# A change to a kernel

A Trainium2 kernel in raw Bass. Each change is traced through the code before it is run; then its result is given, and at the end why.

## The inputs

From the reference program:

~~~python
D_MODEL = 1024
BATCH = 1
SEQ = 256
DEPTH = 1
DEC_BATCH = 8
DEC_SEQ = 8
PAST_LEN = 2048
PAGE_SIZE = 128
D_MIX = D_MODEL
CONV_W = D_MIX // 2
CONV_GROUPS = 8
CONV_K = 3
LRU_W = D_MIX - CONV_W
LRU_HEADS = 8
LRU_HEAD_DIM = LRU_W // LRU_HEADS
LRU_CONV_K = 4
LRU_C = 8.0
N_EXPERTS = 32
TOP_K = 4
D_FF = D_MODEL
SWIGLU_LIMIT = 7.0
SWIGLU_ALPHA = 1.702
MOE_BLOCK = 128
LN_EPS = 1e-5
RMS_EPS = 1e-6
DEEPNORM_ALPHA = (2.0 * DEPTH) ** 0.25
DEEPNORM_BETA = (8.0 * DEPTH) ** -0.25
IN_COLS = 3 * CONV_W + 2 * LRU_W
kernel_name = "hybrid_conv_rglru_moe_decoder_step"
~~~

The reference program's inputs, by name, type and shape:

~~~text
x_prompt: float32 [1, 256, 1024]
x_sample: float32 [8, 8, 1024]
state_conv_a: float32 [1, 8, 2, 512]
state_conv_b: float32 [1, 8, 3, 512]
state_lru_h: float32 [1, 8, 512]
w_in: float32 [1, 1024, 2560]
conv_a_w: float32 [1, 3, 512]
conv_b_w: float32 [1, 4, 512]
conv_b_b: float32 [1, 512]
lru_wa: float32 [1, 8, 64, 64]
lru_ba: float32 [1, 512]
lru_wi: float32 [1, 8, 64, 64]
lru_bi: float32 [1, 512]
lru_lambda: float32 [1, 512]
gn_a: float32 [1, 512]
gn_b: float32 [1, 512]
w_out: float32 [1, 1024, 1024]
ln1_g: float32 [1, 1024]
ln1_b: float32 [1, 1024]
router_w: float32 [1, 1024, 32]
router_b: float32 [1, 32]
exp_w_gate: float32 [1, 32, 1024, 1024]
exp_b_gate: float32 [1, 32, 1024]
exp_w_up: float32 [1, 32, 1024, 1024]
exp_b_up: float32 [1, 32, 1024]
exp_w_down: float32 [1, 32, 1024, 1024]
exp_b_down: float32 [1, 32, 1024]
ln2_g: float32 [1, 1024]
ln2_b: float32 [1, 1024]
~~~

## The kernel

This version passes the check below. Parts that the changes do not touch are left out, as marked.

~~~python
import math
from contextlib import ExitStack
import concourse.bass as bass
from concourse import mybir
P = 128
D = 1024
CH = D // P
SEQ = 256
NB, DS = 8, 8
T = SEQ + NB * DS
TILES = [(0, 128), (128, 128), (256, 64)]
CW = 512
CT = CW // P
HIST = 3
SEG = HIST + DS
S0 = HIST + SEQ
FW = S0 + NB * SEG
OW = FW - HIST
NE, TOPK = 32, 4
UT = 64
MAXU = NE + T * TOPK // UT
TABW = MAXU + 2
HALF = D // 2
SLOTW = 4 * D
NSLOT = 6
ALPHA = 2.0 ** 0.25
LIMIT, SWISH = 7.0, 1.702
LN_EPS, RMS_EPS = 1e-5, 1e-6
LRU_C = 8.0
GELU_A, GELU_B = 0.044715, math.sqrt(2.0 / math.pi)
ROW_WA, ROW_WB, ROW_CB, ROW_BA, ROW_BI, ROW_LAM, ROW_GA, ROW_GB = 0, 3, 7, 8, 9, 10, 11, 12
ROW_SA, ROW_SB, ROW_H0, ROWS = 13, 29, 53, 61
OUT_PA, OUT_PB, OUT_PH, OUT_SA, OUT_SB, OUT_SH, OUTS = 0, 2, 5, 6, 22, 46, 54
IN_GROUPS = [(3, 3), (4, 4), (2, 5), (0, 3), (1, 4)]
LRU_BANKS = [(4, 5), (6, 1), (0, 0)]
CONV_BANKS = [(2, 3), (4, 5), (0, 0)]
LOGIT_BANKS = [1, 7, 3]
SUM_BANKS = [(5, 6), (7, 4), (2, 2)]
PRIOR = [0, 0, 0, 3, 2, 2]
FIRST_BANKS = (4, 5, 6, 7)
NORM_ORDER = (0, 2, 1)
def hybrid_layer(nc, a):
    fp32, bf16 = mybir.dt.float32, mybir.dt.bfloat16
    i32, u32 = mybir.dt.int32, mybir.dt.uint32
    ALU, ACT, AX = mybir.AluOpType, mybir.ActivationFunctionType, mybir.AxisListType
    with ExitStack() as ctx:
        def sb(name, shape, dt=fp32):
            return ctx.enter_context(nc.sbuf_tensor(name, shape, dt))
        def sem(name):
            return ctx.enter_context(nc.semaphore(name))
# ... lines 51 to 79 left out
        AREA = 15600
        area = sb("area", [P, AREA])
        at = [0]
        def carve(parts, *dims):
            n = math.prod(dims)
            v = area[0:parts, at[0]:at[0] + n]
            at[0] += n
            assert at[0] <= AREA, at[0]
            return v if len(dims) == 1 else v.rearrange("p (a b) -> p a b", b=dims[1])
# ... lines 89 to 149 left out
        bank = [ctx.enter_context(nc.psum_tensor(f"bank{i}", [P, 512], fp32)) for i in range(8)]
        S = {n: sem(n) for n in (
# ... lines 152 to 162 left out
            "gate_done gate_free up_done up_free sig_done glu_ok hid_ok "
            "member_ok gathered rows_ok xu_psum xu_ok hu_psum hu_ok y_done y_ok "
            "gated_ok spread_psum spread_ok biased seeded combined "
            "ln2_centred ln2_var ln2_rstd ln2_norm out_dma dve_step act_step pool_step").split()}
# ... lines 167 to 176 left out
        def slot_src(s, e):
            m = experts[s // 2]
            rows = m[e, (s % 2) * HALF:(s % 2 + 1) * HALF, :] if isinstance(e, int) else \
                m[bass.ds(e, 1), (s % 2) * HALF:(s % 2 + 1) * HALF, :].rearrange("o k n -> (o k) n")
            return rows.rearrange("(p c) n -> p (c n)", p=P)
        def slot(s):
            return ring[:, s, :].rearrange("p (c n) -> p c n", n=D)
        def sum_bank(t, h_):
            b = bank[SUM_BANKS[t][h_]]
            return b[:, :] if t < 2 else b[UT * h_:UT * h_ + UT, :]
        def sample_cols(v_, j):
            w_ = v_[:, j, S0:OW]
            return bass.AP(tensor=w_.tensor, offset=w_.offset, ap=[w_.ap[0], (SEG, NB), (1, DS)])
        @block.sync
        def _(sp):
# ... lines 192 to 241 left out
            sp.wait_ge(S["tab_ok"], 1)
            def expert_load(e, before):
                used = sp.value_load(units_through[0:1, before], min_val=1, max_val=MAXU)
                for s in range(NSLOT):
                    sp.wait_ge(half_used[s // 2] if s % 2 == 0 else S[product_done[s // 2]], used)
                    sp.dma_start(ring[:, s, :], slot_src(s, e)).then_inc(slot_loaded[s], 16)
# ... lines 248 to 257 left out
        def _(pool):
            g = nc.gpsimd
            step = [0]
            def settle(ins):
                step[0] += 1
                ins.then_inc(S["pool_step"], 1)
                pool.wait_ge(S["pool_step"], step[0])
# ... lines 265 to 275 left out
            g.tensor_copy(iota_s[:, :], iota_i[:, 0:UT]).then_inc(S["consts_ok"], 1)
            g.tensor_scalar(unit_steps[:, :], iota_i[:, 1:T // UT], UT, None, ALU.mult).then_inc(S["consts_ok"], 1)
            pool.wait_ge(S["consts_ok"], 5)
            settle(g.iota(iota_i[:, 0:TABW], pattern=[[UT, TABW]], base=1, channel_multiplier=0))
# ... lines 280 to 292 left out
            def put(col, n, src):
                return g.tensor_copy(states[:, :, col:col + n], src)
            def put_samples(j, col, n, src, first_col):
                return g.tensor_copy(
                    states[:, j, col:col + n * NB].rearrange("p (b k) -> p b k", k=n),
                    src.rearrange("p (b s) -> p b s", s=SEG)[:, :, first_col:first_col + n])
# ... lines 299 to 316 left out
        def _(act):
            s_ = nc.scalar
            step = [0]
            def settle(ins):
                step[0] += 1
                ins.then_inc(S["act_step"], 1)
                act.wait_ge(S["act_step"], step[0])
# ... lines 324 to 353 left out
            def gate_sigmoids(j):
                act.wait_ge(S["gates_psum"], j + 1)
                s_.activation(decay[:, j, :], bank[4][:, 0:OW], ACT.Sigmoid, bias=chan[:, j, ROW_BA:ROW_BA + 1])
                s_.activation(drive[:, j, :], bank[5][:, 0:OW], ACT.Sigmoid, bias=chan[:, j, ROW_BI:ROW_BI + 1])\
                    .then_inc(S["sig_ok"], 1)
# ... lines 359 to 392 left out
            def send_states():
                    act.wait_ge(S["states_psum"], 1)
                    s_.copy(states_out, bank[6][0:OUTS, :]).then_inc(S["states_sb"], 1)
                    act.wait_ge(S["states_sb"], 1)
                    for name, col, n in (("prompt_conv_a", OUT_PA, 2), ("prompt_conv_b", OUT_PB, 3),
                                         ("prompt_lru_h", OUT_PH, 1),
                                         ("sample_conv_a", OUT_SA, 16), ("sample_conv_b", OUT_SB, 24),
                                         ("sample_lru_h", OUT_SH, 8)):
                        dst = a[name][0]
                        if "conv" in name:
                            dst = dst.rearrange("b k c -> (b k) c")
                        act.dma_start(dst, states_out[col:col + n, :]).then_inc(S["states_dma"], 16)
            def x1t(t):
                act.wait_ge(S["x1t_psum"], NORM_ORDER.index(t) + 1)
                if t < 2:
                    for h_ in range(2):
                        last = s_.copy(xT[:, 4 * h_:4 * h_ + 4, t * P:(t + 1) * P],
                                       bank[((2, 3), (4, 5))[t][h_]][:, :].rearrange("p (c n) -> p c n", c=4))
                else:
                    last = s_.copy(xT[:, :, 2 * P:T], bank[0][:, :].rearrange("p (c n) -> p c n", c=CH))
                last.then_inc(S["x1t_act"], 1)
            def logit_parts(t):
                n = TILES[t][1]
                act.wait_ge(S["part_psum"], NORM_ORDER.index(t) + 1)
                if t < 2:
                    s_.copy(logit_part[:, t, :], bank[LOGIT_BANKS[t]][:, 0:n]).then_inc(S["part_ok"], 1)
                else:
                    s_.copy(logit_part[:, t, :].rearrange("p (a n) -> p a n", n=UT),
                            bank[LOGIT_BANKS[t]][:, 0:UT].unsqueeze(1).to_broadcast([P, 2, UT]))\
                        .then_inc(S["part_ok"], 1)
# ... lines 423 to 454 left out
            n_last = act.value_load(last_unit[0:1, 0:1], min_val=NE - 1, max_val=MAXU - 1)
            def unit(u, more_to_come):
                act.wait_ge(S["gate_free"], u + 1)
                s_.activation(sig, g_min, ACT.Sigmoid, scale=SWISH).then_inc(S["sig_done"], 1)
                if more_to_come:
                    act.wait_ge(S["gathered"], u + 2)
                    s_.copy(x_rows, bank[3][:, :]).then_inc(S["rows_ok"], 1)
                act.wait_ge(S["spread_psum"], u + 1)
                s_.copy(spread, bank[0][:, 0:T]).then_inc(S["spread_ok"], 1)
                act.wait_ge(S["hu_psum"], u + 1)
                s_.copy(hTu, bank[1][:, :]).then_inc(S["hu_ok"], 1)
                if more_to_come:
                    act.wait_ge(S["xu_psum"], u + 2)
                    s_.copy(xTu, bank[3][:, :]).then_inc(S["xu_ok"], 1)
                act.wait_ge(S["y_done"], u + 1)
                s_.copy(y_rows, bank[1][:, :]).then_inc(S["y_ok"], 1)
            with act.Fori(0, n_last) as u:
                unit(u, True)
            unit(n_last, False)
            for t, (t0, n) in enumerate(TILES):
                act.wait_ge(S["ln2_var"], t + 1)
                s_.activation(rstd[0:n, t:t + 1], rstd[0:n, t:t + 1], ACT.Sqrt).then_inc(S["ln2_rstd"], 1)
        @block.vector
        def _(dve):
            v = nc.vector
            step = [0]
            def settle(ins):
                step[0] += 1
                ins.then_inc(S["dve_step"], 1)
                dve.wait_ge(S["dve_step"], step[0])
# ... lines 485 to 508 left out
            dve.wait_ge(S["lam_exp"], 1)
            v.tensor_scalar(w, q, 1.0, None, ALU.add).then_inc(S["lam_w"], 1)
            dve.wait_ge(S["lam_w"], 1)
            settle(v.tensor_scalar(d, w, -1.0, None, ALU.add))
            settle(v.tensor_scalar(rec, d, 1e-30, None, ALU.max))
            settle(v.reciprocal(rec, rec))
            settle(v.tensor_tensor(rec, rec, q, ALU.mult))
            settle(v.tensor_scalar(extra, d, 0.0, None, ALU.is_equal))
            settle(v.tensor_tensor(extra, extra, q, ALU.mult))
            dve.wait_ge(S["lam_ln"], 1)
# ... lines 519 to 521 left out
            settle(v.tensor_tensor(res, res, extra, ALU.add))
            v.tensor_scalar(lam8[:, 0, :], res, -LRU_C, None, ALU.mult)
            v.tensor_scalar(lam8[:, 1, :], res, LRU_C, None, ALU.mult).then_inc(S["lam_ok"], 1)
            dve.wait_ge(S["hist_ok"], CT)
            dve.wait_ge(S["pads_ok"], 1)
# ... lines 527 to 551 left out
            def masked_v(j):
                dve.wait_ge(S["proj_done"], 3 * CT + j + 1)
                v.tensor_tensor(cv_pad[:, j, HIST:S0], bank[j][:, 0:SEQ], gate_c[:, j, 0:SEQ], ALU.mult)\
                    .then_inc(S["cv_ok"], 1)
                v.tensor_tensor(cv_pad[:, j, S0:FW].rearrange("p (b s) -> p b s", s=SEG)[:, :, HIST:SEG],
                                bank[j][:, SEQ:T].rearrange("p (b s) -> p b s", s=DS),
                                gate_c[:, j, SEQ:T].rearrange("p (b s) -> p b s", s=DS), ALU.mult)\
                    .then_inc(S["cv_ok"], 1)
# ... lines 560 to 588 left out
            def conv_a_tile(j):
                dve.wait_ge(S["cv_ok"], 2 * (j + 1))
                settle(v.tensor_scalar(conv_a[:, j, :], cv_pad[:, j, 1:1 + OW], chan[:, j, ROW_WA:ROW_WA + 1],
                                       None, ALU.mult))
                for k in range(1, 3):
                    last = v.scalar_tensor_tensor(conv_a[:, j, :], cv_pad[:, j, 1 + k:1 + k + OW],
                                                  chan[:, j, ROW_WA + k:ROW_WA + k + 1], conv_a[:, j, :],
                                                  ALU.mult, ALU.add)
                    if k == 1:
                        settle(last)
                last.then_inc(S["conv_ok"], 1)
            def gated_a(j):
                dve.wait_ge(S["proj_done"], 4 * CT + j + 1)
                dve.wait_ge(S["gained_ok"], j + 1)
                for dst, conv, s in ((mixT[:, j, :], conv_gained, "bank_dve"),
                                     (plain_a[:, j, 0:T], conv_a, "plain_ok")):
                    v.tensor_tensor(dst[:, 0:SEQ], bank[j][:, 0:SEQ], conv[:, j, 0:SEQ], ALU.mult)
                    v.tensor_tensor(dst[:, SEQ:T].rearrange("p (b s) -> p b s", s=DS),
                                    bank[j][:, SEQ:T].rearrange("p (b s) -> p b s", s=DS), sample_cols(conv, j),
                                    ALU.mult).then_inc(S[s], 1)
# ... lines 609 to 612 left out
            def inv_rms_in(col, s):
                for n, c0, c1 in ((P, col, col + 2), (UT, col + 2, col + 3)):
                    last = v.tensor_scalar(rms[0:n, c0:c1], bank[7][0:n, c0:c1], 1.0 / CW, RMS_EPS, ALU.mult, ALU.add)
                settle(last)
                v.reciprocal(rms[:, col:col + 2], rms[:, col:col + 2])
                v.reciprocal(rms[0:UT, col + 2:col + 3], rms[0:UT, col + 2:col + 3]).then_inc(S[s], 1)
# ... lines 619 to 626 left out
            def add_product(t, banks, col, s):
                n = TILES[t][1]
                for h_ in range(2):
                    src = banks[h_][0:n, :] if t < 2 else banks[h_][UT * h_:UT * h_ + UT, :]
                    last = v.scalar_tensor_tensor(x[0:n, t, h_ * 512:(h_ + 1) * 512], src,
                                                  rms[0:n, col + t:col + t + 1],
                                                  x[0:n, t, h_ * 512:(h_ + 1) * 512], ALU.mult, ALU.add)
                last.then_inc(S[s], 1)
# ... lines 635 to 643 left out
            def moments(halves, t, n, s):
                v.bn_stats(stats[0:n, t, 0:6], halves[0])
                settle(v.bn_stats(stats[0:n, t, 6:12], halves[1]))
                settle(v.bn_aggr(mean_var[0:n, t, :], stats[0:n, t, :].rearrange("p (a b) -> p a b", b=6)))
                settle(v.tensor_scalar(rstd[0:n, t:t + 1], mean_var[0:n, t, 1:2], LN_EPS, None, ALU.add))
                v.reciprocal(rstd[0:n, t:t + 1], rstd[0:n, t:t + 1]).then_inc(S[s], 1)
            def offset(t):
                v.scalar_tensor_tensor(shift[:, t:t + 1], mean_var[:, t, 0:1], -1.0, rstd[:, t:t + 1],
                                       ALU.mult, ALU.mult).then_inc(S["shift_ok"], 1)
            def affine(dst, t, n, centred, count, root, s, order):
                v.scalar_tensor_tensor(dst[0:n, t, :], dst[0:n, t, :], mean_var[0:n, t, 0:1], ln_g[0:n, :],
                                       ALU.subtract, ALU.mult).then_inc(S[centred], 1)
                dve.wait_ge(S[centred], count)
                dve.wait_ge(S[root], order.index(t) + 1)
                v.scalar_tensor_tensor(dst[0:n, t, :], dst[0:n, t, :], rstd[0:n, t:t + 1], ln_b[0:n, :],
                                       ALU.mult, ALU.add).then_inc(s, 1)
            dve.wait_ge(S["ln1_in"], 32)
            def residual(t):
                n, i = TILES[t][1], NORM_ORDER.index(t)
                dve.wait_ge(S["out_psum"], i + 1)
                dve.wait_ge(S["lru_left"], 3)
                add_product(t, [bank[i] for i in CONV_BANKS[t]], 3, "resid_ok")
                dve.wait_ge(S["resid_ok"], i + 1)
                moments([x[0:n, t, h_ * HALF:(h_ + 1) * HALF] for h_ in range(2)], t, n, "var_ok")
            def best_experts(t):
# ... lines 669 to 671 left out
                settle(v.max(top_v[0:n, t, :], logits[0:n, t, :]))
                v.tensor_scalar(gsum[0:n, t:t + 1], top_v[0:n, t, 0:1], -1.0, None, ALU.mult).then_inc(S["top_ok"], 1)
                settle(v.max_index(top_i[0:n, t, :].bitcast(u32), top_v[0:n, t, :], logits[0:n, t, :]))
                settle(v.tensor_copy(top_f[0:n, t, :], top_i[0:n, t, 0:TOPK].bitcast(u32)))
# ... lines 676 to 680 left out
            def normed_gates(t):
                n = P
                dve.wait_ge(S["exp_ok"], NORM_ORDER.index(t) + 1)
                settle(v.reciprocal(gsum[0:n, 3 + t:4 + t], gsum[0:n, 3 + t:4 + t]))
                settle(v.tensor_scalar(gates[0:n, t, :], gates[0:n, t, :], gsum[0:n, 3 + t:4 + t], None, ALU.mult))
            residual(0)
            dve.wait_ge(S["states_ok"], 1)
# ... lines 688 to 696 left out
            def members(dst, where, u):
                for t in range(3):
                    last = v.tensor_scalar(dst[:, t, :], iota_s[:, :], unit_base[:, u], where(t),
                                           ALU.add, ALU.is_equal)
                last.then_inc(S["member_ok"], 1)
            dve.wait_ge(S["rank_psum"], 1)
            rank = bank[6][:, 0:3 * NE].rearrange("p (t e) -> p t e", e=NE)
            settle(v.scalar_tensor_tensor(first_place[:, :], rank[:, :, 0], 1.0, chosen_f[:, :, 0], ALU.add, ALU.mult))
            members(first_member, lambda t: first_place[:, t:t + 1], slice(0, 1))
            counts = bank[6][:, 3 * NE:4 * NE]
            settle(v.tensor_tensor(more, counts.unsqueeze(2).to_broadcast([P, NE, T // UT - 1]),
# ... lines 708 to 710 left out
            v.tensor_copy(units_through[:, :], ends[0:1, 1:NE + 1])
            v.tensor_scalar(last_unit[:, :], ends[0:1, NE:NE + 1], -1.0, None, ALU.add)
            v.tensor_scalar(ended, ends[:, 1:NE + 1], part_1[:, 0:1], None, ALU.is_lt)
            settle(v.scalar_tensor_tensor(pos, ends[:, 0:NE].unsqueeze(1).to_broadcast([P, 3, NE]), float(UT),
                                          rank, ALU.mult, ALU.add))
            v.reduce_sum(expert_col, ended, AX.X).then_inc(S["expert_col_ok"], 1)
            settle(v.scalar_tensor_tensor(place, pos, 1.0, chosen_f, ALU.add, ALU.mult))
            def gated_members(src, e):
                for t in range(3):
                    last = v.tensor_scalar(gated[:, t, :].rearrange("p (h s) -> p h s", h=2),
                                           src[:, t, :].unsqueeze(1).to_broadcast([P, 2, UT]),
                                           gate_of[:, t, e], None, ALU.mult)
                last.then_inc(S["gated_ok"], 1)
            for t in range(3):
# ... lines 725 to 731 left out
            dve.wait_ge(S["expert_psum"], 1)
            v.tensor_scalar(unit_expert[:, :], bank[0][0:1, 0:TABW], float(NE - 1), None, ALU.min)\
                .then_inc(S["tab_ok"], 1)
            dve.wait_ge(S["tab_ok"], 1)
# ... lines 736 to 750 left out
            n_last = dve.value_load(last_unit[0:1, 0:1], min_val=NE - 1, max_val=MAXU - 1)
            def unit(u, then=None):
                dve.wait_ge(S["gate_done"], u + 1)
                v.tensor_scalar(g_min, bank[0][:, :], LIMIT, None, ALU.min).then_inc(S["gate_free"], 1)
                if then:
                    next_expert, next_unit = then
                    dve.wait_ge(S["gated_ok"], u + 1)
                    members(member, lambda t: place[:, t, next_expert], next_unit)
                dve.wait_ge(S["sig_done"], u + 1)
                v.tensor_tensor(g_min, g_min, sig, ALU.mult).then_inc(S["glu_ok"], 1)
                dve.wait_ge(S["up_done"], u + 1)
                v.tensor_scalar(up_clip, bank[1][:, :], LIMIT, -LIMIT, ALU.min, ALU.max).then_inc(S["up_free"], 1)
                dve.wait_ge(S["up_free"], u + 1)
                dve.wait_ge(S["glu_ok"], u + 1)
                v.scalar_tensor_tensor(hid, up_clip, 1.0, g_min, ALU.add, ALU.mult).then_inc(S["hid_ok"], 1)
                if then:
                    dve.wait_ge(S["gu_bias_used"], u + 1)
                    v.tensor_copy(bias_sel[:, :], four_ident[0:3 * NE, next_expert].to_broadcast([3 * NE, UT]))\
                        .then_inc(S["sel_ok"], 1)
                    dve.wait_ge(S["spread_psum"], u + 1)
                    dve.wait_ge(S["member_ok"], u + 2)
                    gated_members(member, next_expert)
# ... lines 773 to 778 left out
            with dve.Fori(0, n_last) as u:
                e = dve.value_load(unit_expert[0:1, bass.ds(u + 1, 1)], min_val=0, max_val=NE - 1)
                unit(u, (bass.ds(e, 1), bass.ds(u + 1, 1)))
            unit(n_last)
            dve.wait_ge(S["ln2_in"], 32)
            for t, (t0, n) in enumerate(TILES):
# ... lines 785 to 797 left out
        def _(pe):
# ... lines 799 to 809 left out
            def by_channel():
                pe.wait_ge(S["params_in"], 16 * 11)
                for j in range(CT):
                    last = nc.tensor.transpose(bank[3][:, j * 64:j * 64 + ROWS], params[:, j * P:(j + 1) * P],
                                               ident[0:ROWS, 0:ROWS])
                last.then_inc(S["chan_psum"], 1)
            def gate_products(j):
                pe.wait_ge(S["xc_ok"], j + 1)
                if j:
                    pe.wait_ge(S["sig_ok"], j)
                mm(bank[4][:, 0:OW], wa_bd[:, j, :], xc[:, j, :], start=True, stop=True)
                mm(bank[5][:, 0:OW], wi_bd[:, j, :], xc[:, j, :], start=True, stop=True)\
                    .then_inc(S["gates_psum"], 1)
            def sum_squares(col, ok, s):
                pe.wait_ge(S[ok], 1)
                for t, (t0, n) in enumerate(TILES):
                    last = mm(bank[7][0:n, col + t:col + t + 1], sq_sum[:, col // 3, t0:t0 + n], ones[:, 0:1],
                              start=True, stop=True)
                last.then_inc(S[s], 1)
            seen = [0] * NSLOT
            first_slot = IN_GROUPS[0][1]
            seen[first_slot] = 1
            w = ring[:, first_slot, :].rearrange("p (c n) -> p c n", n=CW)
            for c in range(CH):
                pe.wait_ge(first_rows[c] if c < CH - 1 else slot_loaded[first_slot], 16)
                for j in range(CT):
                    last = mm(bank[FIRST_BANKS[j]][:, 0:T], w[:, c, j * P:(j + 1) * P], xT[:, c, :],
                              start=c == 0, stop=c == CH - 1)
                    if c == CH - 1:
                        last.then_inc(S["proj_done"], 1)
                if c == 3:
                    by_channel()
            freed = {2: ("gl_ok", 1), 3: ("c_ok", 1), 4: ("cv_ok", 2)}
            for gi, (g, s) in enumerate(IN_GROUPS):
                if gi == 0:
                    continue
                seen[s] += 1
                w = ring[:, s, :].rearrange("p (c n) -> p c n", n=CW)
                for j in range(CT):
                    if j == 0:
                        pe.wait_ge(slot_loaded[s], 16 * seen[s])
                    if gi == 1 and j == 3:
                        pe.wait_ge(S["chan_ok"], 1)
                    if gi > 1:
                        name, per = freed[gi]
                        pe.wait_ge(S[name], per * (j + 1))
                    for c in range(CH):
                        last = mm(bank[j][:, 0:T], w[:, c, j * P:(j + 1) * P], xT[:, c, :],
                                  start=c == 0, stop=c == CH - 1)
                    last.then_inc(S["proj_done"], 1)
                    if gi == 2:
                        if j == 0:
                            pe.wait_ge(S["gatew_in"], 64)
                        gate_products(j)
                    if gi == 4 and j == 1:
                        pe.wait_ge(S["consts_ok"], 6)
                        sum_squares(0, "sqb_ok", "rmsb_psum")
            def out_product(t, banks, grp, s):
                t0, n = TILES[t]
                sides = [(h_, c) for h_ in range(2) for c in range(CT)] if t < 2 else \
                    [(h_, c) for c in range(CT) for h_ in range(2)]
                for h_, c in sides:
                    out = bank[banks[h_]][0:n, :] if t < 2 else bank[banks[h_]][UT * h_:UT * h_ + UT, :]
                    last = mm(out, mixT[:, grp * CT + c, t0:t0 + n], slot(s)[:, c, h_ * 512:(h_ + 1) * 512],
                              start=c == 0, stop=c == CT - 1, skip_group_check=t == 2)
                return last
            pe.wait_ge(S["yb_ok"], 1)
            pe.wait_ge(slot_loaded[5], 32)
            pe.wait_ge(S["sig_ok"], CT)
            for t in range(3):
                if t:
                    pe.wait_ge(S["bank_dve"], CT)
                    pe.wait_ge(S["plain_ok"], CT)
                if t == 1:
                    sum_squares(3, "sqa_ok", "rmsa_psum")
                out_product(t, LRU_BANKS[t], 1, 5).then_inc(S["lru_psum"], 1)
            pe.wait_ge(slot_loaded[3], 48)
            for i, t in enumerate(NORM_ORDER):
                if i:
                    pe.wait_ge(S["lru_left"], 3)
                out_product(t, CONV_BANKS[t], 0, 3).then_inc(S["out_psum"], 1)
            def states_rows():
                pe.wait_ge(S["states_ok"], 1)
                for j in range(CT):
                    last = nc.tensor.transpose(bank[6][0:OUTS, j * P:(j + 1) * P], states[:, j, 0:OUTS],
                                               ident[:, :])
                last.then_inc(S["states_psum"], 1)
            pe.wait_ge(S["router_in"], 32)
            pe.wait_ge(S["four_ok"], 1)
            def x1t(t):
                t0, n = TILES[t]
                pe.wait_ge(x1_ok[t], 1)
                for c in range(CH):
                    b, col = ((2, 4)[t] + c // 4, (c % 4) * P) if t < 2 else (0, c * n)
                    last = nc.tensor.transpose(bank[b][:, col:col + n], x[0:n, t, c * P:(c + 1) * P],
                                               ident[0:n, 0:n])
                last.then_inc(S["x1t_psum"], 1)
            def router(t):
                t0, n = TILES[t]
                pe.wait_ge(S["x1t_act"], NORM_ORDER.index(t) + 1)
                for c in range(CH):
                    j = c % 4
                    last = mm(bank[LOGIT_BANKS[t]][j * NE:(j + 1) * NE, 0:n], router_w[:, c, :], xT[:, c, t0:t0 + n],
                              start=c < 4, stop=c >= 4, tile_position=(0, j * NE), skip_group_check=True)
                last.then_inc(S["part_psum"], 1)
            def logit_sum(t):
                pe.wait_ge(S["part_ok"], NORM_ORDER.index(t) + 1)
                mm(bank[LOGIT_BANKS[t]][:, 0:NE], logit_part[:, t, :], four_ident[:, :], start=True, stop=True)\
                    .then_inc(S["logit_psum"], 1)
            def stay_warm(n, b=2):
                for _ in range(n):
                    mm(bank[b][:, 0:CH * NE], ident[:, :], router_w[:, :, :].rearrange("p c e -> p (c e)"),
                       start=True, stop=True)
            first, second, third = NORM_ORDER
            x1t(first)
            stay_warm(2, 6)
            router(first)
            x1t(second)
            stay_warm(2, 6)
            logit_sum(first)
            router(second)
            logit_sum(second)
            states_rows()
            stay_warm(1)
            x1t(third)
            stay_warm(2)
            router(third)
            logit_sum(third)
            stay_warm(4)
            pe.wait_ge(S["states_sb"], 1)
            pe.wait_ge(S["chosen_ok"], 3)
            for t, (t0, n) in enumerate(TILES):
                for t2 in range(t):
                    mm(bank[6][:, t * NE:(t + 1) * NE], ones_bf[:, :], chosen[:, t2, :],
                       start=t2 == 0, stop=False)
                before_it = earlier_bf[:, :] if t < 2 else earlier_twice[:, :, :].rearrange("p a n -> p (a n)")
                mm(bank[6][:, t * NE:(t + 1) * NE], before_it, chosen[0:n, t, :],
                   start=t == 0, stop=True)
            for t, (t0, n) in enumerate(TILES):
                last = mm(bank[6][:, 3 * NE:4 * NE], ones_bf[0:n, :], chosen[0:n, t, :],
                          start=t == 0, stop=t == 2)
            last.then_inc(S["rank_psum"], 1)
            def gather():
                for k in range(8):
                    for side in range(2):
                        last = mm(bank[3][side * UT:(side + 1) * UT, :], member[:, k // 3, :],
                                  x_parts[:, k, side * HALF:(side + 1) * HALF], start=k == 0, stop=k == 7,
                                  skip_group_check=True)
                last.then_inc(S["gathered"], 1)
            def first_gather():
                for t, (t0, n) in enumerate(TILES):
                    for side in range(2):
                        last = mm(bank[3][side * UT:(side + 1) * UT, :], first_member[0:n, t, :],
                                  x[0:n, t, side * HALF:(side + 1) * HALF], start=t == 0, stop=t == 2,
                                  skip_group_check=True)
                last.then_inc(S["gathered"], 1)
            def transposed(b, src, s):
                for c in range(4):
                    last = nc.tensor.transpose(bank[b][:, c * P:(c + 1) * P],
                                               src.rearrange("p (k c) -> p c k", c=4)[:, c, :], ident[:, :])
                last.then_inc(S[s], 1)
            stay_warm(2)
            pe.wait_ge(S["member_ok"], 1)
            first_gather()
            pe.wait_ge(S["expert_col_ok"], 1)
            mm(bank[0][0:1, 0:TABW], expert_col[0:TABW, :], ident[0:TABW, 0:TABW], start=True, stop=True)\
                .then_inc(S["expert_psum"], 1)
            pe.wait_ge(S["rows_ok"], 1)
            transposed(3, x_rows, "xu_psum")
            pe.wait_ge(S["gated_ok"], 1)
            for t, (t0, n) in enumerate(TILES):
                last = nc.tensor.transpose(bank[1][0:NE, t0:t0 + n], gate_of[0:n, t, :], ident[0:n, 0:n])
            last.then_inc(S["gates_T_psum"], 1)
            pe.wait_ge(S["tab_ok"], 1)
            n_last = pe.value_load(last_unit[0:1, 0:1], min_val=NE - 1, max_val=MAXU - 1)
            def product(b, m, left, s, e, between=None):
                for hf in range(2):
                    pe.wait_ge(slot_loaded[2 * m + hf], e * 16 + 16 * (PRIOR[2 * m + hf] + 1))
                    w = slot(2 * m + hf)
                    for c in range(4):
                        lhsT = left[:, c * P + hf * UT:c * P + hf * UT + UT]
                        end = hf == 1 and c == 3
                        for side in range(2):
                            last = mm(bank[b][side * UT:(side + 1) * UT, :], lhsT,
                                      w[:, c, side * HALF:(side + 1) * HALF],
                                      start=m == 2 and hf == 0 and c == 0, stop=end, skip_group_check=True)
                    if hf == 0:
                        last.then_inc(half_used[m], 1)
                        if between:
                            between()
                last.then_inc(S[s], 1)
            def biased(b, m):
                for side in range(2):
                    last = mm(bank[b][side * UT:(side + 1) * UT, :], bias_sel[:, :],
                              bias_parts[:, m, side * HALF:(side + 1) * HALF], start=True, stop=False, skip_group_check=True)
                return last
            def gated_biases():
                pe.wait_ge(S["down_bias_in"], 16)
                pe.wait_ge(S["gates_T_ok"], 1)
                for t, (t0, n) in enumerate(TILES):
                    for h_ in range(2):
                        last = mm(sum_bank(t, h_), gates_T[:, t0:t0 + n], down_bias[:, 2 * h_:2 * h_ + 2, :],
                                  start=True, stop=False, skip_group_check=True)
                    last.then_inc(S["biased"], 1)
            def combine(u, final=False):
                pe.wait_ge(S["spread_ok"], u + 1)
                pe.wait_ge(S["y_ok"], u + 1)
                for t, (t0, n) in enumerate(TILES):
                    for h_ in range(2):
                        last = mm(sum_bank(t, h_), spread[UT * h_:UT * h_ + UT, t0:t0 + n],
                                  y_rows[UT * h_:UT * h_ + UT, :], start=False, stop=final, skip_group_check=True)
                    if final:
                        last.then_inc(S["combined"], 1)
            def unit(u, e, results, more_to_come=True):
                pe.wait_ge(S["xu_ok"], u + 1)
                pe.wait_ge(S["sel_ok"], u + 1)
                biased(0, 0)
                product(0, 0, xTu, "gate_done", e, between=results)
                biased(1, 1).then_inc(S["gu_bias_used"], 1)
                product(1, 1, xTu, "up_done", e)
                if more_to_come:
                    pe.wait_ge(S["parts_ok"], 3)
                    pe.wait_ge(S["low_zero"], 1)
                    pe.wait_ge(S["member_ok"], u + 2)
                    gather()
                pe.wait_ge(S["gate_free"], u + 1)
                pe.wait_ge(S["gated_ok"], u + 1)
                for t, (t0, n) in enumerate(TILES):
                    last = nc.tensor.transpose(bank[0][:, t0:t0 + n], gated[0:n, t, :], ident[0:n, 0:n])
                last.then_inc(S["spread_psum"], 1)
                pe.wait_ge(S["hid_ok"], u + 1)
                transposed(1, hid, "hu_psum")
                if more_to_come:
                    pe.wait_ge(S["rows_ok"], u + 2)
                    transposed(3, x_rows, "xu_psum")
                pe.wait_ge(S["hu_ok"], u + 1)
                product(1, 2, hTu, "y_done", e)
            pe.wait_ge(S["bias_split"], 1)
            unit(0, 0, gated_biases)
            pe.wait_ge(S["seeded"], 1)
            with pe.Fori(0, n_last - 1) as before:
                e = pe.value_load(unit_expert[0:1, bass.ds(before + 1, 1)], min_val=0, max_val=NE - 1)
                pe.wait_ge(S["spread_ok"], before + 1)
                unit(before + 1, e, lambda: combine(before))
            e = pe.value_load(unit_expert[0:1, bass.ds(n_last, 1)], min_val=0, max_val=NE - 1)
            pe.wait_ge(S["spread_ok"], n_last)
            unit(n_last, e, lambda: combine(n_last - 1), more_to_come=False)
            combine(n_last, final=True)
_INS = ["x_prompt", "x_sample", "state_conv_a", "state_conv_b", "state_lru_h", "w_in", "conv_a_w", "conv_b_w",
        "conv_b_b", "lru_wa", "lru_ba", "lru_wi", "lru_bi", "lru_lambda", "gn_a", "gn_b", "w_out", "ln1_g", "ln1_b",
        "router_w", "router_b", "exp_w_gate", "exp_b_gate", "exp_w_up", "exp_b_up", "exp_w_down", "exp_b_down",
        "ln2_g", "ln2_b"]
_OUTS = [("y_prompt", (1, SEQ, D)), ("y_sample", (NB, DS, D)), ("prompt_conv_a", (1, 1, 2, CW)),
         ("prompt_conv_b", (1, 1, 3, CW)), ("prompt_lru_h", (1, 1, CW)), ("sample_conv_a", (1, NB, 2, CW)),
         ("sample_conv_b", (1, NB, 3, CW)), ("sample_lru_h", (1, NB, CW))]
def kernel(**inputs):
    import numpy as np
    import concourse.bacc as bacc
    from concourse.bass_utils import run_bass_kernel_spmd
    nc = bacc.Bacc("TRN2", target_bir_lowering=False, num_devices=1)
    arrays, args = {}, {}
    for name in _INS:
        v = np.ascontiguousarray(inputs[name])
        arrays[f"in_{name}"] = v
        args[name] = nc.dram_tensor(f"in_{name}", v.shape, mybir.dt.from_np(v.dtype), kind="ExternalInput").ap()
    for name, shape in _OUTS:
        args[name] = nc.dram_tensor(f"out_{name}", shape, mybir.dt.float32, kind="ExternalOutput").ap()
    hybrid_layer(nc, args)
    r = run_bass_kernel_spmd(nc, [arrays], core_ids=[0])
    return tuple(r.results[0][f"out_{name}"] for name, _ in _OUTS)
~~~

## The check

Each version is built for the chip and then run in the instruction-level simulator with its race detector on. The run must end, and the outputs must be finite and agree with the reference within bounds. A version can fail by a data race, a semaphore race, a deadlock, NaN or inf, wrong values, a read of memory that it has not written, or a refusal by the build. The simulator fills memory that was never written with NaN and refuses most reads of bytes that still belong to an earlier tile.

## Change 1, to the kernel above

~~~diff
--- before.py
+++ after.py
@@ -1020,7 +1020,7 @@
                                   y_rows[UT * h_:UT * h_ + UT, :], start=False, stop=final, skip_group_check=True)
                     if final:
                         last.then_inc(S["combined"], 1)
-            def unit(u, e, results, more_to_come=True):
+            def unit(u, e, results=None, more_to_come=True, before_spread=None):
                 pe.wait_ge(S["xu_ok"], u + 1)
                 pe.wait_ge(S["sel_ok"], u + 1)
                 biased(0, 0)
@@ -1032,6 +1032,8 @@
                     pe.wait_ge(S["low_zero"], 1)
                     pe.wait_ge(S["member_ok"], u + 2)
                     gather()
+                if before_spread:
+                    before_spread()
                 pe.wait_ge(S["gate_free"], u + 1)
                 pe.wait_ge(S["gated_ok"], u + 1)
                 for t, (t0, n) in enumerate(TILES):
@@ -1050,7 +1052,7 @@
             with pe.Fori(0, n_last - 1) as before:
                 e = pe.value_load(unit_expert[0:1, bass.ds(before + 1, 1)], min_val=0, max_val=NE - 1)
                 pe.wait_ge(S["spread_ok"], before + 1)
-                unit(before + 1, e, lambda: combine(before))
+                unit(before + 1, e, before_spread=lambda: combine(before))
             e = pe.value_load(unit_expert[0:1, bass.ds(n_last, 1)], min_val=0, max_val=NE - 1)
             pe.wait_ge(S["spread_ok"], n_last)
             unit(n_last, e, lambda: combine(n_last - 1), more_to_come=False)
~~~

### Trace

**Step 1. The hunks in order.**
- Hunk 1: `unit` on the PE gets `results=None` and a new argument `before_spread=None`.
- Hunk 2: `before_spread()` is called after the `more_to_come` gather and before the `gate_free` wait that guards the transposes into bank 0.
- Hunk 3: in the `Fori` body, `combine(before)` is passed as `before_spread` instead of as `results`. It waits on `spread_ok` and `y_ok`, reads `spread` and `y_rows`, and writes banks 5, 6, 7, 4, 2.

**Step 2. Do the call signatures still work?** Unit 0 passes `gated_biases` as `results`, and the last unit passes `lambda: combine(n_last - 1)`. Loop units leave `results` as None, and `product` guards with `if between:`. `before_spread` defaults to None elsewhere. No operand or shape changes, so this closes.

**Step 3. Can `spread` be overwritten before the later combine reads it?** On the first trip, before = 0 and unit 1 runs. ACT rewrites `spread` in its unit 1 after `act.wait_ge(S["spread_psum"], u + 1)`, value 2. The PE increments `spread_psum` on the last transpose of unit 1, which now follows the combine. The Trainium skill's TensorE page states that matmuls start and complete in program order, so the combine has finished reading by then. The same holds on a middle trip, such as before = 9 with value 11.

**Step 4. Can `y_rows` be overwritten early?** ACT rewrites it after `y_done` reaches 2 in unit 1. That increment comes from `product(1, 2, hTu, "y_done", e)`, after the combine. This closes on the same order.

**Step 5. Can the moved waits block?** `y_ok` ≥ 1 needs ACT's unit 0 copy, which needs `y_done` ≥ 1, issued at the end of PE unit 0. ACT's earlier unit 0 waits, such as `xu_psum` ≥ 2, are met by PE work in unit 0. `spread_ok` ≥ 1 was already awaited before the unit began. Nothing waits on a later PE instruction, so no cycle appears.

**Step 6. Which waits left the old position, and what followed them?** Formerly, `between()` ran inside `product(0, 0, ...)` after its first half, so `pe.wait_ge(S["y_ok"], u + 1)` preceded `biased(1, 1)`. `biased` writes `bank[b]` with `start=True`, so it overwrites bank 1, both 64-partition sides. Bank 1 is also the source of ACT's `s_.copy(y_rows, bank[1][:, :]).then_inc(S["y_ok"], 1)`. The question is whether anything still orders unit 0's read before unit 1's `biased(1, 1)`.

**Step 7. The PE waits in front of `biased(1, 1)` on before = 0.**
- `spread_ok` ≥ 1: ACT's spread copy is issued before the y copy in its unit 0, so it says nothing of the y copy.
- `xu_ok` ≥ 2: `s_.copy(xTu, bank[3][:, :])` also precedes `act.wait_ge(S["y_done"], u + 1)`.
- `sel_ok` ≥ 2: DVE issues it in its unit 0 after `gu_bias_used`, with no wait on ACT's y copy.
- `slot_loaded` for slots 0 and 1: the loads wait on `half_used` and `product_done`, which count PE products. They need no y copy.
- `unit_expert` is read by `value_load` from a table written earlier.

No `y_ok` wait remains there, and no other printed increment follows ACT's y copy. ACT's first wait of its next unit, `gate_free` ≥ 2, comes after the copy, but its `sig_done` reaches no PE wait before `biased(1, 1)`.

**Step 8. Can other waits for bank 1 serve?** `hid_ok` follows DVE's read of bank 1 for `up_clip`, and `hu_ok` follows ACT's read for `hTu`. Both belong to the preceding contents of the bank. The y product is the last content, and only `y_ok` reports that it has been read.

**Step 9. The consequence.** After `y_done` = 1, ACT reads bank 1 while the PE may run the `product(0, 0, ...)` matmuls and then `biased(1, 1)`. The 16-odd matmuls into bank 0 delay the write, but a delay is not an order. The Trainium skill's PSUM page requires semaphore guarding per bank and quadrant, and lists a TensorE write against a ScalarE read as a collision. A middle trip repeats this with `y_ok` value before + 1. The last unit still passes combine as `between`, so its `y_ok` wait precedes its `biased(1, 1)`.

**Step 10. Remaining places.** The sum banks 2, 4, 5, 6, 7 are not touched by `gather` (bank 3) or the transposes (bank 0), and PE order covers the accumulation. The omitted lines cannot add a wait inside the fully printed PE `unit`.

**Step 11. Weighing.** The move is sound for `spread` and `y_rows`, and no deadlock is found. The lost order is between ACT's read of bank 1 for `y_rows` and the PE's `biased(1, 1)` in every loop unit, from the first trip. The race detector is expected to report that pair before any values are compared.

Verdict before the run: it fails with a data race (chance of passing: 5 in 100).

### Result

The version failed with a data race.

~~~text
PsumBankConflict: PSUM bank conflict (core 0): PE WRITE(bank1) and the earlier Activation READ(bank1) both use PSUM bank 1, partitions 0-31, and nothing orders them: the earlier instruction is Activation instruction #103 and engine PE is only synchronized with Activation instructions through #102.
Prior Instruction I-424 : ACT TensorCopy wait:S[y_done]>=R[Activation_tmp_409] out=[dt.float32@area_set+9491:[[15600, 128], [1, 512]]] in=[dt.float32@bank1_set:[[512, 128], [1, 512]]]  update:S[y_ok]++1
Current Instruction I-1565 :  PE Matmult out=[dt.float32@bank1_set:[[512, 64], [1, 512]]] in=[dt.bfloat16@bias_parts_set+1024:[[2048, 96], [1, 512]], dt.bfloat16@bias_sel_set:[[64, 96], [1, 64]]] start_tensor_calc=True stop_tensor_calc=False tile_size=(128, 64) tile_position=(0, 0) 
~~~

## Trying a fix

Steps 6, 7 and 9 found this: the Activation READ of bank1, #103, is the `y_rows` copy, and the PE WRITE is `biased(1, 1)`. PE knows Activation only through #102. A repair must restore the `y_ok` wait at `between()`, leaving `combine` moved.

~~~diff
--- before.py
+++ after.py
@@ -1053,5 +1053,5 @@
                 e = pe.value_load(unit_expert[0:1, bass.ds(before + 1, 1)], min_val=0, max_val=NE - 1)
                 pe.wait_ge(S["spread_ok"], before + 1)
-                unit(before + 1, e, before_spread=lambda: combine(before))
+                unit(before + 1, e, lambda: pe.wait_ge(S["y_ok"], before + 1), before_spread=lambda: combine(before))
             e = pe.value_load(unit_expert[0:1, bass.ds(n_last, 1)], min_val=0, max_val=NE - 1)
             pe.wait_ge(S["spread_ok"], n_last)
~~~

In loop unit `before + 1`, `between()` now waits for `y_ok` at `before + 1`, so `biased(1, 1)` follows ACT's read of bank 1. The original kernel waited for that count at that place, so no cycle is added. The second `y_ok` wait in `combine` is already met. The moved reads of `spread` and `y_rows` still precede the increments that release ACT's rewrites. A fault hidden by the first report remains the small risk. Chance of passing: 94 in 100.

The patched version passed the check.

The run confirms that bank 1 is now ordered and that no further fault shows; the patched version was not run on a chip. It cures the fault and keeps the late combine. The cause's "must restore the `y_ok` wait at `between()`" is too strong: any place after the preceding unit's `y_done` increment and ahead of `biased(1, 1)` serves. At `between()`, the second half of `product(0, 0, ...)` also waits for ACT's copy, which the fault does not require.

## Why change 1 failed

The rule comes from the Trainium skill's PSUM page: a TensorE write must be semaphore-ordered behind another engine's read of the same bank and quadrant. Before the change, the `y_ok` wait inside `combine` ran at `between()` and so protected `biased(1, 1)` as well. A chip run (not run) could be harmed: the page measured such collisions as error 1004 with mostly wrong read data, and late reads would take the new contents.

The trace in hindsight. The trace's forecast was right, by the right cause; steps 6 and 7 decided it. One clause of step 7 is false: "no other printed increment follows ACT's y copy". The next ACT unit's `sig_done` follows it, as the same step then says, and so do that unit's `rows_ok`, `spread_ok`, `hu_ok` and `xu_ok`. Each reaches the PE, directly or through a DVE semaphore such as `hid_ok`, only at a wait after `biased(1, 1)`, so the conclusion stands. Step 8's "only `y_ok` reports that it has been read" holds only in the same sense, for the waits ahead of `biased(1, 1)`. The recounts hold: 16 product matmuls into bank 0, `spread_psum` 11 for before = 9. The patched version's pass agrees with steps 3 to 5 that the late combine is sound in the simulator.

To carry over. When code that holds a semaphore wait is moved later in an engine's stream, list every instruction between the old and new place and check whether that wait also guarded one of them, such as a matmul that overwrites a PSUM bank another engine is still copying out.
